# A change to a kernel

A Trainium2 kernel in raw Bass. Each change is traced through the code before it is run; then its result is given, and at the end why.

## The inputs

From the reference program:

~~~python
D_MODEL = 1024
BATCH = 1
SEQ = 512
DEPTH = 1
DEC_BATCH = 8
DEC_SEQ = 8
PAST_LEN = 2048
PAGE_SIZE = 128
R_HEAD_DIM = 64
R_HEADS = D_MODEL // (2 * R_HEAD_DIM)
R_WIDTH = R_HEADS * R_HEAD_DIM
DECAY_LORA = 64
AAA_LORA = 64
GATE_LORA = 128
LNX_EPS = 64e-5
F_HEAD_DIM = 64
F_HEADS = D_MODEL // (2 * F_HEAD_DIM)
F_WIDTH = F_HEADS * F_HEAD_DIM
Q_BLOCK = 128
N_EXPERTS = 64
TOP_K = 6
N_GROUPS = 8
TOPK_GROUPS = 4
EXPERT_FF = 256
SHARED_FF = 256
ROUTED_SCALE = 2.5
NORM_EPS = 1e-6
OFF_R = 0
OFF_K = OFF_R + R_WIDTH
OFF_V = OFF_K + R_WIDTH
OFF_WLO = OFF_V + R_WIDTH
OFF_ALO = OFF_WLO + DECAY_LORA
OFF_GLO = OFF_ALO + AAA_LORA
R_COLS = OFF_GLO + GATE_LORA
OFF_FQ = R_COLS
OFF_FK = OFF_FQ + F_WIDTH
OFF_FV = OFF_FK + F_WIDTH
OFF_FF = OFF_FV + F_WIDTH
OFF_GR = OFF_FF + F_HEADS
OFF_GF = OFF_GR + D_MODEL
IN_COLS = OFF_GF + D_MODEL
kernel_name = 'rwkv7_fox_moe_adaln_step'
F32 = jnp.float32
~~~

The reference program's inputs, by name, type and shape:

~~~text
x_prompt: float32 [1, 512, 1024]
x_sample: float32 [8, 8, 1024]
c_prompt: float32 [1, 1024]
c_sample: float32 [8, 1024]
cache_k: float32 [160, 128, 8, 64]
cache_v: float32 [160, 128, 8, 64]
cache_logf: float32 [160, 128, 8]
page_table: int32 [8, 16]
state_wkv: float32 [8, 8, 64, 64]
state_shift: float32 [8, 1024]
w_ada: float32 [1024, 6144]
b_ada: float32 [6144]
norm1_g: float32 [1024]
w_in: float32 [1024, 5384]
mu_shift: float32 [1792]
w0: float32 [512]
w_w2: float32 [64, 512]
a0: float32 [512]
w_a2: float32 [64, 512]
w_g2: float32 [128, 512]
k_k: float32 [512]
k_a: float32 [512]
r_k: float32 [8, 64]
lnx_w: float32 [512]
lnx_b: float32 [512]
b_f: float32 [8]
w_br_r: float32 [512, 1024]
w_br_f: float32 [512, 1024]
w_out: float32 [1024, 1024]
norm2_g: float32 [1024]
w_router: float32 [1024, 64]
e_bias: float32 [64]
w_exp_gate: float32 [64, 1024, 256]
w_exp_up: float32 [64, 1024, 256]
w_exp_down: float32 [64, 256, 1024]
w_sh_gate: float32 [1024, 256]
w_sh_up: float32 [1024, 256]
w_sh_down: float32 [256, 1024]
normf_g: float32 [1024]
~~~

## The kernel

This version passes the check below. Parts that the changes do not touch are left out, as marked.

~~~python
from contextlib import ExitStack
import numpy as np
import concourse.bass as bass
from concourse import mybir
ALU = mybir.AluOpType
ACT = mybir.ActivationFunctionType
AX = mybir.AxisListType
F32 = mybir.dt.float32
I32 = mybir.dt.int32
U32 = mybir.dt.uint32
D = 1024
DC = D // 128
NP_ = 512
NB = 8
NS = 8
NSM = NB * NS
NT = NP_ + NSM
NTP = NP_ // 128
NTT = NTP + 1
H = 8
HD = 64
W = H * HD
NPAIR = H // 2
RC = 3 * W + 256
RCH = RC // 128
OFQ, OFK, OFV, OFF_, OGR, OGF = RC, RC + W, RC + 2 * W, RC + 3 * W, RC + 3 * W + H, RC + 3 * W + H + D
NCOL = NT + NB
# ... lines 28 to 32 left out
TOPK = 6
EFF = 256
ROUTED_SCALE = 2.5
EPS = 1e-6
LNX_EPS = 64e-5
# ... lines 38 to 40 left out
BIG = 1e30
# ... lines 42 to 50 left out
def tile_rows(i):
    return 128 if i < NTP else NSM
def build(nc, t, o):
    ctx = ExitStack()
    with ctx:
        ARENA = 53156
        arena = ctx.enter_context(nc.sbuf_tensor("arena", [128, ARENA], F32))
        psum = ctx.enter_context(nc.psum_tensor("psum", [128, 8, 512], F32))
        def view(off, *dims):
            n = int(np.prod(dims))
            assert off + n <= ARENA, (off, dims)
            a = arena[:, off:off + n]
            if len(dims) == 2:
                a = a.rearrange("p (a b) -> p a b", a=dims[0])
            elif len(dims) == 3:
                a = a.rearrange("p (a b c) -> p a b c", a=dims[0], b=dims[1])
            return a
# ... lines 68 to 76 left out
        ident, ones = take(128), take(128)
        up_incl, up_strict, low_neg, blk64 = take(128), take(128), take(128), take(128)
        same = take(8, 128)
        level = take(6, 128)
        mask_p, mask_s = take(4, 128), take(4, 128)
        segment = take(NT)
        head0 = at[0]
        head_rows = take(NB, H, NS)
        cP, fold, fold_s = view(head0, DC, 32), view(head0 + 256, 32), view(head0 + 288, NSM)
        head8 = take(H, NS)
        neg_new = take(NB, NSM)
        tri8 = take(NS)
        lower16 = take(128)
        PAR = take(64)
        mu_c = take(RCH)
        w0c, w0n, a0c, kkc, kac, ka1, rkc, lwc, lbc = [take(NPAIR) for _ in range(9)]
        bf_c, eps1, epsx = take(1), take(1), take(1)
        ss, rstd = take(8), take(8)
# ... lines 95 to 97 left out
        cum, fabs, lf_tmp = take(NT), take(NT), take(64)
# ... lines 99 to 105 left out
        hT = take(DC, NCOL)
        PM = take(RCH, NT)
        qT, kT, vtok = take(NPAIR, NT), take(NPAIR, NT), take(NTT, W)
        ring0 = at[0]
        wring = [take(DC, 512) for _ in range(3)]
        wdown = view(ring0 + 5632, 2, D)
        small0 = at[0]
        KK, AA, LW, CC, GG, BV = [take(NPAIR, NT) for _ in range(6)]
# ... lines 114 to 124 stand in the diff
        sqjunk = view(small0 + 4 * 2304, D)
        raw = [view(small0 + 4 * 2304 + k * 600, 1 + NP_ + NB * (NS + 1)) for k in range(2)]
        sstate = view(small0 + 4 * 2304 + 1300, D)[0:NB]
        slot2 = ring0 + 2 * DC * 512
        fT = view(slot2 + 2600, NT)
        ktok = view(slot2, NTT, W)
        lftok = view(slot2 + 2560, NTT, H)
        lora_wa, lora_g = view(small0 + 5 * 2304, W), view(small0 + 5 * 2304 + W, W)
        exp_neg = [view(slot2 + 600 * k, NT) for k in range(2)]
# ... lines 134 to 137 left out
        TM = [[view(ring0 + 1536 + 384 * p, 3, 128) for p in range(NPAIR)],
              [view(PM0 + 12 * NT + 384 * p, 3, 128) for p in range(3)] + [view(small0 - 1024, 3, 128)]]
# ... lines 140 to 146 left out
        eye64 = lf_tmp
        assert TI0 + 4096 <= small0 - 1024
# ... lines 149 to 151 left out
        Pb, PTb = [view(off, 512) for off in (small0 + 5 * 2304, small0 + 5 * 2304 + 512, PM0 + 4096)], [view(small0 + 5 * 2304 + 1024 + 512 * k, 512) for k in range(2)]
        lf_pages, rev = view(small0 + 4 * 2304, PG, H), view(small0 + 4 * 2304 + 1024, H, PG)
        yfT = CC
        vpage = [view(ring0 + 2048 * k, 4, W) for k in range(5)]
        kpage = [view(PM0, 4, W), view(PM0 + 2048, 4, W), view(ring0 + 5 * 2048, 4, W)]
        KTb = [view(PM0 + 4096 + 512 * k, 512) for k in range(6)]
# ... lines 158 to 163 left out
        page_ids = take_small(1).bitcast(I32)
# ... lines 165 to 254 left out
        c_landed, g_landed, x_landed, par_landed = sem("c_landed"), sem("g_landed"), sem("x_landed"), sem("par_landed")
        pool_const, dve_const = sem("pool_const"), sem("dve_const")
        c_exp, c_ready = sem("c_exp"), sem("c_ready")
        ada_ps, ada_cp, ada_bc, ada_out = sem("ada_ps"), sem("ada_cp"), sem("ada_bc"), sem("ada_out")
        ada_rows = sem("ada_rows")
        mod_stored, bc_landed = sem("mod_stored"), sem("bc_landed")
        sq1, ms1, sqrt1, h_ready = sem("sq1"), sem("ms1"), sem("sqrt1"), sem("h_ready")
        tr1, ev1 = sem("tr1"), sem("ev1")
        pj_ps, pj_out = sem("pj_ps"), sem("pj_out")
        mixed = sem("mixed")
        v_ps, v_out, f_act, lf_done = sem("v_ps"), sem("v_out"), sem("f_act"), sem("lf_done")
        shift_out = sem("shift_out")
        kt_ps, lf_out = sem("kt_ps"), sem("lf_out")
        out_sem = sem("out_sem")
        order_dve, order_act, order_pool = sem("order_dve"), sem("order_act"), sem("order_pool")
# ... lines 270 to 306 left out
        def n_items(eng):
            eng.wait_ge(items_stored, 32)
            return eng.value_load(itemD[0:1, 128:129], min_val=2 * ((NT * TOPK) // 128) - 4, max_val=2 * (NE // 2 + (NT * TOPK) // 128) - 4)
# ... lines 310 to 317 left out
        def halves(i):
            return [slice(0, 64), slice(64, 128)][0:tile_rows(i) // 64]
# ... lines 320 to 328 left out
        def _(sp):
            def load(dst, src, s):
                sp.dma_start(dst, src).then_inc(s, 16)
            def store(dst, src, s=out_sem):
# ... lines 333 to 338 stand in the diff
                slot, landed = wring[slot_of[n]], w_landed[slot_of[n]]
                if n >= 3:
                    s, v = block_used(max(m for m in range(n) if slot_of[m] == slot_of[n]))
                    sp.wait_ge(s, v)
                if kind == "ada":
                    src = t['w_ada'].rearrange("(p c) n -> p c n", c=DC)[:, :, 512 * j:512 * j + 512]
                elif kind == "in":
                    a, b = in_cols[j]
                    slot = slot[:, :, 0:b - a]
                    src = t['w_in'].rearrange("(p c) n -> p c n", c=DC)[:, :, a:b]
                elif kind == "gate":
                    src = t['w_in'].rearrange("(p c) n -> p c n", c=DC)[:, :, j:j + 512]
                elif kind == "out":
                    src = t['w_out'].rearrange("(c p) n -> p c n", p=128)[:, :, 512 * j:512 * j + 512]
                elif kind == "shared":
                    slot = slot.rearrange("p c n -> p (c n)")
                    load(slot[:, 0:2048].rearrange("p (c n) -> p c n", c=DC), t['w_sh_gate'].rearrange("(p c) n -> p c n", c=DC), landed)
                    slot, src = slot[:, 2048:4096].rearrange("p (c n) -> p c n", c=DC), t['w_sh_up'].rearrange("(p c) n -> p c n", c=DC)
# ... lines 357 to 377 stand in the diff
            load(lora_wa[64:128], t['w_a2'], lora_landed)
            load(lora_g, t['w_g2'], lora_landed)
            for n in range(10, 14):
                weights(n)
            for i in range(NTT):
                r = tile_rows(i)
# ... lines 384 to 388 left out
                store(vd, vtok[0:r, i, :], kv_stored)
                sp.wait_ge(lf_out, i + 1)
                store(kd, ktok[0:r, i, :], kv_stored)
                store(ld, lftok[0:r, i, :], kv_stored)
            def ada_bias(j):
                load(rows_l[j % 2][64:65], t['b_ada'].rearrange("(a n) -> a n", a=1)[:, 512 * j:512 * j + 512], w_landed[j % 2])
            sp.wait_ge(kv_stored, 16 * 3 * NTT)
            sp.wait_ge(v_ps, NTT + 1)
            store(hD, hT.rearrange("p c n -> p (c n)"), kv_stored)
            ada_bias(4)
            ada_bias(5)
            for j in range(4, 12):
                if j + 2 < 12:
                    weights(8 + j + 2)
# ... lines 403 to 406 left out
                store(modD[:, 512 * j:512 * j + 512], rows_l[j % 2][0:NB + 1], mod_stored)
# ... lines 408 to 472 left out
            for i in range(NTT):
                sp.wait_ge(h_ready, 5 + i + 1)
# ... lines 475 to 485 left out
            def load_down(e, u):
                src = t['w_exp_down'][bass.ds(e, 1)]
# ... lines 488 to 517 left out
            for q, i in enumerate(yk_order):
                r = tile_rows(i)
                src = ykD.rearrange("(t k) d -> t k d", k=8)[128 * i:128 * i + r, 0:TOPK]
                for half in range(2):
# ... lines 522 to 525 left out
                    if q == NTT - 1:
                        load(ykb[n][0:r, :, 512 * half:512 * half + 512], src[:, :, 512 * half:512 * half + 512], landed)
                    elif half == 0:
                        load(ykb[n][0:r], src, landed)
            for q, i in enumerate(yk_order):
                sp.wait_ge(h_ready, 10 + q + 1)
                dst = o['y_prompt'][0, 128 * i:128 * i + 128] if i < NTP else o['y_sample'].rearrange("b t d -> (b t) d")
                store(dst, x1[0:tile_rows(i), i, :])
# ... lines 534 to 546 stand in the diff
                ins.then_inc(order_pool, 1)
                pool.wait_ge(order_pool, n[0])
            def select(dst, pattern, base, mult, op=ALU.is_ge, fill=0.0):
# ... lines 550 to 558 stand in the diff
            select(up_strict, [[1, 128]], -1, -1)
            then(pool.memset(low_neg, 0.0))
            select(low_neg, [[-1, 128]], 0, 1, fill=-BIG)
            then(pool.memset(same.rearrange("p a b -> p (a b)"), 1.0))
            for m in range(7):
                b = 2 ** m
                v = same[:, m, :].rearrange("p (k j) -> p k j", j=b)
                select(v, [[-b, 128 // b], [0, b]], 0, 1)
                select(v, [[b, 128 // b], [0, b]], b - 1, -1)
            then(pool.memset(segment, 1.0))
# ... lines 569 to 576 stand in the diff
                    for g in range(2):
                        if m == 0:
                            pool.wait_ge(at_out, 8 * i + 4 * g + 4)
                        if m == 2:
                            pool.wait_ge(t_add, lv(i, 0, g))
                        elif m > 2:
                            pool.wait_ge(p_ps, lv(i, m - 2, g))
                        elif i > 0:
                            pool.wait_ge(p_ps, lv(i - 1, 4 + m, g))
                        for sl in halves(i):
                            ins = pool.tensor_tensor(ML[g][m % 2][sl], AT[i % 2][sl, 4 * g:4 * g + 4, sl],
                                                     level[sl, m, sl].unsqueeze(1).broadcast_to([64, 4, 64]), ALU.mult)
                        ins.then_inc(ml_done, 1)
            pool.wait_ge(par_landed, 16 * 10)
            pool.wait_ge(yr_done, NPAIR)
            pool.indirect_dma_start(lf_pages.rearrange("g s h -> g (s h)"), None, t['cache_logf'].rearrange("n s h -> n (s h)"),
                                    bass.IndirectOffsetOnAxis(page_ids, 0)).then_inc(lf_landed, 16)
# ... lines 594 to 603 left out
            pool.wait_ge(h_ready, 5 + NTT)
# ... lines 605 to 618 left out
            def gather(item, u, first=False):
# ... lines 620 to 623 left out
                if u == 0:
                    pool.indirect_dma_start(hg[0], None, h2D, bass.IndirectOffsetOnAxis(g_idx[0], 0),
                                            bounds_check=item + (NT - 1), oob_is_err=False).then_inc(hg_landed[0], 16)
                else:
                    pool.indirect_dma_start(hg[1][:, 0:512], None, h2D.rearrange("t (s d) -> (t s) d", s=2), bass.IndirectOffsetOnAxis(g_idx[1], 0),
                                            bounds_check=item + (2 * NT - 1), oob_is_err=False).then_inc(hg_landed[1], 16)
            def scatter(item, u, stored):
# ... lines 631 to 636 left out
                if u == 0:
                    pool.indirect_dma_start(ykD, bass.IndirectOffsetOnAxis(s_idx[0], 0), ye[0], None,
                                            bounds_check=item + (NT * 8 - 1), oob_is_err=False).then_inc(y_stored[0], 16)
                else:
                    pool.indirect_dma_start(ykD.rearrange("t (s d) -> (t s) d", s=2), bass.IndirectOffsetOnAxis(s_idx[1], 0), ye[1][:, 0:512], None,
                                            bounds_check=item + (2 * NT * 8 - 1), oob_is_err=False).then_inc(y_stored[1], 16)
# ... lines 643 to 658 left out
        def _(act):
            n = [0]
            def then(ins):
                n[0] += 1
                ins.then_inc(order_act, 1)
                act.wait_ge(order_act, n[0])
            signalled = {at_ex.name: 32}
            def done(ins, s):
                signalled[s.name] = signalled.get(s.name, 0) + 1
                ins.then_inc(s, 1)
                act.wait_ge(s, signalled[s.name])
# ... lines 670 to 676 stand in the diff
            act.wait_ge(ms1, 1)
            act.activation(rstd, rstd, ACT.Sqrt).then_inc(sqrt1, 1)
            for i in range(NTT + 1):
                T = tile_rows(i) if i < NTT else NB
                for half in range(2):
                    act.wait_ge(tr1, 2 * i + half + 1)
# ... lines 683 to 689 stand in the diff
                a, b = psum[:, 2 * (m % 3), 0:NCOL // 2], psum[:, 2 * (m % 3) + 1, 0:NCOL // 2]
                if m < RCH:
                    if m >= 2:
                        act.wait_ge(mixed, m - 1)
# ... lines 694 to 697 left out
                    act.activation(rs[:, :, 1:], b[:, SPLIT:SPLIT + NSM].rearrange("p (b s) -> p b s", b=NB), ACT.Copy)
                    act.activation(rs[:, :, 0], b[:, SPLIT + NSM:], ACT.Copy).then_inc(pj_out, 1)
                else:
                    k = (m - RCH) % NPAIR
# ... lines 702 to 707 stand in the diff
            act.activation(fT[0:H, NCOL // 2:], psum[0:H, 1, 0:NT - NCOL // 2], ACT.Identity, bias=bf_c[0:H, :]).then_inc(f_act, 1)
            act.wait_ge(f_act, 1)
            then(act.activation(fabs[0:H], fT[0:H], ACT.Abs))
            then(act.activation(fabs[0:H], fabs[0:H], ACT.Exp, scale=-1.0))
            act.activation(fabs[0:H], fabs[0:H], ACT.Ln, bias=1.0).then_inc(f_act, 1)
            act.wait_ge(mixed, RCH)
            done(act.activation(PM[0:64, 12, :], PM[0:64, 12, :], ACT.Tanh), lora_in)
            done(act.activation(PM[:, 13, :], PM[:, 13, :], ACT.Sigmoid), lora_in)
            for q in range(3 * NPAIR):
                act.wait_ge(lora_ps, q + 1)
                p, k = q // 3, q % 3
                for a, b, bank in ((0, NP_, 2 * (q % 3)), (NP_, NT, 2 * (q % 3) + 1)):
                    src = psum[:, bank, 0:b - a]
                    if k == 0:
                        ins = act.activation(LW[:, p, a:b], src, ACT.Sigmoid, bias=w0c[:, p:p + 1])
                    elif k == 1:
                        ins = act.activation(AA[:, p, a:b], src, ACT.Sigmoid, bias=a0c[:, p:p + 1])
                    else:
                        ins = act.activation(GG[:, p, a:b], src, ACT.Copy)
                ins.then_inc(lora_out, 1)
            def ada_part(j):
                act.wait_ge(ada_ps, j + 1)
                if j >= 6:
                    act.wait_ge(ada_bc, j - 1)
                act.activation(part_l[j % 2], psum[:, 6 + j % 2, :], ACT.Copy).then_inc(ada_cp, 1)
            def ada_row(j):
                act.wait_ge(ada_bc, j + 1)
# ... lines 735 to 737 left out
            def kk_root(p):
                act.wait_ge(kk_n2, p + 1)
                act.activation(BV[:, p, 0:NP_], psum[:, 2 * (p % 2), :], ACT.Sqrt)
                act.activation(BV[:, p, NP_:], psum[:, 2 * (p % 2) + 1, 0:NSM], ACT.Sqrt).then_inc(kk_norm, 1)
# ... lines 742 to 778 left out
            def turned(i, pairs):
                T = tile_rows(i)
# ... lines 781 to 784 left out
            for i in range(NTT):
                T = tile_rows(i)
# ... lines 787 to 814 left out
            act.activation(Rb[0:NSM].rearrange("s a b -> s (a b)"), psum[0:NSM, 4, :], ACT.Copy).then_inc(ro_out, 1)
            act.wait_ge(u_ps, NTP + 1)
            act.activation(Ub[0:NSM].rearrange("s a b -> s (a b)"), psum[0:NSM, 3, :], ACT.Copy).then_inc(u_out, 1)
# ... lines 818 to 824 left out
            for p in range(NPAIR):
                act.wait_ge(ln_var, p + 1)
                act.activation(khat[:, p, 0:NP_], psum[:, 4 + 2 * (p % 2), :], ACT.Sqrt, bias=epsx, scale=1.0 / HD)
                act.activation(khat[:, p, NP_:], psum[:, 5 + 2 * (p % 2), 0:NSM], ACT.Sqrt, bias=epsx, scale=1.0 / HD).then_inc(ln_sd, 1)
# ... lines 829 to 852 left out
            def exponents(a, m):
                act.wait_ge(at_mx, 32 + a + 1)
                part = Ssb[a % 2][:, 512 * m:512 * m + 512 + (64 if m == 3 else 0)]
                act.activation(part, part, ACT.Exp, bias=nmx[:, a % 2:a % 2 + 1], accum_out=part_sum[:, a % 2, m:m + 1]).then_inc(at_ex, 1)
# ... lines 857 to 888 left out
            for m in range(DC):
                for k in range(2):
# ... lines 891 to 894 left out
                    b0 = 2 * (j % 4)
                    act.activation(sg[k].rearrange("p (a s) -> p a s", a=2), psum[:, b0:b0 + 2, 0:NT // 2], ACT.Sigmoid).then_inc(mg_sg, 1)
            def turned_h2(i):
                T = tile_rows(i)
                for half in range(2):
                    act.wait_ge(tr1, 12 + 2 * i + half + 1)
                    src = psum[:, 4 + 2 * (i % 2) + half, 0:4 * T].rearrange("p (c s) -> p c s", c=4)
                    act.activation(hT[:, 4 * half:4 * half + 4, 128 * i:128 * i + T], src, ACT.Copy).then_inc(ev1, 1)
            for i in range(NTT):
# ... lines 904 to 909 left out
                act.activation(rstd[0:r, i:i + 1], rstd[0:r, i:i + 1], ACT.Sqrt).then_inc(sqrt1, 1)
# ... lines 911 to 914 left out
            act.activation(score[0:NSM, NTP, :], psum[0:NSM, 3, NTP * NE:NTT * NE], ACT.Sigmoid).then_inc(f_act, 1)
            for i in range(NTT):
                T = tile_rows(i)
# ... lines 918 to 931 left out
            def turned_rows(item, u, first=False):
# ... lines 933 to 935 left out
                if u == 0:
                    act.activation(hgT[0][:, 0:4, :].rearrange("p c s -> p (c s)"), psum[:, 0, :], ACT.Copy).then_inc(ev1, 1)
                else:
                    act.activation(hgT_n[:, 0:2, :].rearrange("p c s -> p (c s)"), psum[:, 0, 0:256], ACT.Copy).then_inc(ev1, 1)
# ... lines 940 to 986 left out
            for q, i in enumerate(yk_order):
                for k in range(2 if q == 0 else 4):
                    ins = act.activation(mix[q][:, k, :], ident, ACT.Copy, scale=wsel[:, i, k:k + 1])
                ins.then_inc(mix_ready, 1)
            def squares(q, half):
                i = yk_order[q]
                r, c = tile_rows(i), slice(512 * half, 512 * half + 512)
                act.wait_ge(x1_done, 10 + 2 * q + half + 1)
                done(act.activation(junk3[0:r], x1[0:r, i, c], ACT.Square, scale=1.0 / 32, accum_out=sq_half[0:r, half, q:q + 1]), sq1)
            def root(q):
                r = tile_rows(yk_order[q])
                act.wait_ge(ms1, 6 + q + 1)
                act.activation(rstd[0:r, q:q + 1], rstd[0:r, q:q + 1], ACT.Sqrt).then_inc(sqrt1, 1)
# ... lines 1000 to 1006 left out
        def _(dve):
            n = [0]
            def then(ins):
                n[0] += 1
                ins.then_inc(order_dve, 1)
                dve.wait_ge(order_dve, n[0])
            signalled = {h_ready.name: NTT, at_oe.name: 16, at_mx.name: 32, lf_done.name: 1}
            def done(ins, s):
                signalled[s.name] = signalled.get(s.name, 0) + 1
                ins.then_inc(s, 1)
                dve.wait_ge(s, signalled[s.name])
            dve.wait_ge(c_exp, 1)
            then(dve.memset(cP.rearrange("p c b -> p (c b)"), 0.0))
            then(dve.tensor_scalar(cE, cE, 1.0, None, ALU.add))
            then(dve.reciprocal(cE, cE))
# ... lines 1022 to 1092 stand in the diff
                dst, dst_s = PM[:, m, 0:NP_], PM[:, m, NP_:].rearrange("p (b s) -> p b s", b=NB)
                rs = r[:, NP_ + 1:].rearrange("p (b s) -> p b s", b=NB)
                dve.tensor_tensor(dst, r[:, 0:NP_], r[:, 1:NP_ + 1], ALU.subtract)
# ... lines 1096 to 1101 stand in the diff
                dve.tensor_copy(vtok[0:r, i, :], psum[0:r, 6 + i % 2, :]).then_inc(v_out, 1)
            dve.wait_ge(f_act, 2)
            dve.scalar_tensor_tensor(fT[0:H], fT[0:H], 0.0, fabs[0:H], ALU.min, ALU.subtract).then_inc(lf_done, 1)
            dve.wait_ge(lf_done, 1)
            dve.tensor_tensor_scan(cum[0:H, 0:NP_], ones[0:H, 0:1].broadcast_to([H, NP_]), fT[0:H, 0:NP_], 0.0, ALU.mult, ALU.add)
            then(dve.tensor_tensor_scan(cum[0:H, NP_:], segment[0:H, NP_:], fT[0:H, NP_:], 0.0, ALU.mult, ALU.add))
            done(dve.tensor_scalar(cum[0:H], cum[0:H], -1.0, None, ALU.mult), lf_done)
            for i in range(NTT):
                r = tile_rows(i)
# ... lines 1111 to 1113 left out
            for p in range(NPAIR):
# ... lines 1115 to 1119 left out
                then(dve.tensor_tensor(c3, c3, c_mid[:, p, :].unsqueeze(2).broadcast_to([128, NTP, 128]), ALU.subtract))
                done(dve.tensor_scalar(KK[:, p, :], PM[:, NPAIR + p, :], kkc[:, p:p + 1], None, ALU.mult), kk_raw)
            for p in range(NPAIR):
# ... lines 1123 to 1128 left out
                then(dve.tensor_scalar(BV[:, p, :], AA[:, p, :], kac[:, p:p + 1], ka1[:, p:p + 1], ALU.mult, ALU.add))
                then(dve.tensor_tensor(k, k, BV[:, p, :], ALU.mult))
                done(dve.scalar_tensor_tensor(BV[:, p, :], r, rkc[:, p:p + 1], k, ALU.mult, ALU.mult), rk_in)
                done(dve.tensor_tensor(LW[:, p, :], CC[:, p, :], LW[:, p, :], ALU.subtract), t1_ready)
# ... lines 1133 to 1144 left out
            def masked_pairs(i, heads):
                T = tile_rows(i)
# ... lines 1147 to 1249 left out
            def past_queries(p):
                if p == 0:
                    dve.wait_ge(ada_bc, 12)
# ... lines 1253 to 1265 left out
            def row_maximum(j):
# ... lines 1267 to 1270 left out
                dve.tensor_reduce(row_mx[:, j % 3:j % 3 + 1], psum[:, j % 3, 0:kw], AX.X, ALU.max, negate=True).then_inc(at_mx, 1)
# ... lines 1272 to 1334 left out
            for m in range(DC):
                for k in range(2):
# ... lines 1337 to 1339 left out
                    b0 = 2 * (j % 4)
# ... lines 1341 to 1348 left out
            def added_out(q):
                i, half = q % NTT, q // NTT
                r, kind = tile_rows(i), i // NTP
# ... lines 1352 to 1357 left out
            for i in range(NTT):
                added_out(NTT + i)
                r, kind = tile_rows(i), i // NTP
                dve.wait_ge(sq1, 5 + i + 1)
                dve.tensor_scalar(rstd[0:r, i:i + 1], ss[0:r, i:i + 1], 1.0 / D, EPS, ALU.mult, ALU.add).then_inc(ms1, 1)
# ... lines 1363 to 1368 left out
            def shared_product(i):
                T = tile_rows(i)
# ... lines 1371 to 1375 left out
            dve.wait_ge(g_landed, 48)
# ... lines 1377 to 1527 left out
            for i in yk_order:
                r, kind = tile_rows(i), i // NTP
                then(dve.tensor_tensor(h2[0:r, i, :], h2[0:r, i, :], g2b[0:r, kind, :], ALU.mult))
                then(dve.tensor_tensor(x1[0:r, i, :], x1[0:r, i, :], h2[0:r, i, :], ALU.add))
            def weighted(q, half):
                i = yk_order[q]
                r, kind, c = tile_rows(i), i // NTP, slice(512 * half, 512 * half + 512)
# ... lines 1535 to 1548 left out
                then(dve.tensor_tensor(acc, acc, g2b[0:r, kind, c], ALU.mult))
                done(dve.tensor_tensor(x, x, acc, ALU.add), x1_done)
            def normed(q):
                i = yk_order[q]
                r = tile_rows(i)
                dve.wait_ge(sq1, 10 + 2 * q + 2)
                dve.scalar_tensor_tensor(rstd[0:r, q:q + 1], sq_half[0:r, 0, q:q + 1], EPS, sq_half[0:r, 1, q:q + 1], ALU.add, ALU.add).then_inc(ms1, 1)
                dve.wait_ge(sqrt1, 6 + q + 1)
                then(dve.reciprocal(rstd[0:r, q:q + 1], rstd[0:r, q:q + 1]))
                dve.scalar_tensor_tensor(x1[0:r, i, :], x1[0:r, i, :], rstd[0:r, q:q + 1], nfb[0:r], ALU.mult, ALU.mult).then_inc(h_ready, 1)
# ... lines 1559 to 1565 left out
        def _(pe):
# ... lines 1567 to 1569 left out
            def ada_products(j, bank, one, bias):
                w = landed(j if j < 4 else 8 + j)
                pe.matmul(psum[0:32, bank, :], one, bias, start=True, stop=False)
                for c in range(DC):
# ... lines 1574 to 1586 stand in the diff
                ada_products(j, 6 + j % 2, ones[64:65, 0:32], rows_l[j % 2][64:65])
            def ada_rows_of(j):
                pe.wait_ge(ada_cp, j + 1)
                if j >= 6:
                    pe.wait_ge(ada_rows, j - 5)
                pe.matmul(psum[0:NB + 1, 4 + j % 2, :], fold[:, 0:NB + 1], part_l[j % 2], start=True, stop=True).then_inc(ada_bc, 1)
# ... lines 1593 to 1606 stand in the diff
                    pe.wait_ge(h_ready, i + 1)
                if i >= 2:
                    pe.wait_ge(ev1, 2 * (i - 1))
                for c in range(DC):
                    src = x_all[0:T, i, c::DC] if i < NTT else sstate[:, c::DC]
# ... lines 1612 to 1621 stand in the diff
                return ins
            m = 0
            for j in range(6):
                w = landed(4 + j)
                a, b = in_cols[j]
                for k in range((b - a) // 128):
                    if m >= 3:
                        pe.wait_ge(pj_out, m - 2)
                    project(m, w[:, :, 128 * k:128 * k + 128], 128, (2 * (m % 3), 2 * (m % 3) + 1)).then_inc(pj_ps, 1)
                    m += 1
            w = landed(10)
            for i in range(NTT):
                r = tile_rows(i)
                if i >= 2:
                    pe.wait_ge(v_out, i - 1)
                for c in range(DC):
                    ins = pe.matmul(psum[0:r, 6 + i % 2, :], hT[:, c, 128 * i:128 * i + r], w[:, c, :], start=(c == 0), stop=(c == DC - 1))
# ... lines 1639 to 1645 stand in the diff
                if i >= 2:
                    pe.wait_ge(lf_out, i - 1)
                for p in range(NPAIR):
                    pe.transpose(psum[0:r, 2 + i % 2, 128 * p:128 * p + 128], kT[:, p, 128 * i:128 * i + r], ident)
                pe.transpose(psum[0:r, 4 + i % 2, 0:H], fT[0:H, 128 * i:128 * i + r], ident[0:H, 0:H]).then_inc(kt_ps, 1)
# ... lines 1651 to 1654 left out
            for q in range(3 * NPAIR):
# ... lines 1656 to 1661 left out
                pe.matmul(psum[:, 2 * (q % 3) + 1, 0:NSM], lhs, rhs[:, NP_:], start=True, stop=True).then_inc(lora_ps, 1)
# ... lines 1663 to 1665 left out
            for p in range(NPAIR):
# ... lines 1667 to 1669 left out
                pe.matmul(psum[:, 2 * (p % 2), :], blk64, BV[:, p, 0:NP_], start=True, stop=True)
                pe.matmul(psum[:, 2 * (p % 2) + 1, 0:NSM], blk64, BV[:, p, NP_:], start=True, stop=True).then_inc(kk_n2, 1)
            def rk_sum(p):
# ... lines 1673 to 1676 left out
                pe.matmul(psum[:, 2 * (p % 2), :], blk64, BV[:, p, 0:NP_], start=True, stop=True)
                pe.matmul(psum[:, 1 + 2 * (p % 2), 0:NSM], blk64, BV[:, p, NP_:], start=True, stop=True).then_inc(rk_ps, 1)
# ... lines 1679 to 1696 left out
            def turned(i, pairs):
                T = tile_rows(i)
# ... lines 1699 to 1707 left out
            def pairwise(i, heads):
                T = tile_rows(i)
# ... lines 1710 to 1869 left out
            for q in range(1 + 2 * NPAIR):
# ... lines 1871 to 1874 left out
                for k in range(4):
                    p = (q - 1) // 2
                    b = 4 * ((q - 1) % 2) + k
                    src = Sst[:, k, :] if q == 0 else rho[:, p, 64 * b:64 * b + 64]
# ... lines 1879 to 1882 left out
            for p in range(NPAIR):
# ... lines 1884 to 1886 left out
                pe.matmul(psum[:, 2 * (p % 2) + 1, 0:NSM], blk64, YT[:, p, NP_:], start=True, stop=True).then_inc(ln_mu, 1)
            for p in range(NPAIR):
# ... lines 1889 to 1892 left out
                pe.matmul(psum[:, 5 + 2 * (p % 2), 0:NSM], blk64, khat[:, p, NP_:], start=True, stop=True).then_inc(ln_var, 1)
# ... lines 1894 to 1896 left out
            def scores(j):
# ... lines 1898 to 1904 left out
                pe.matmul(dst[:, kw - 128:kw], ident, low_neg, start=False, stop=True).then_inc(at_sc, 1)
# ... lines 1906 to 1917 left out
            for j in range(NTP * H):
# ... lines 1919 to 1928 left out
                if j == 11:
                    pe.wait_ge(lf_done, 2 + 1)
                    pe.matmul(psum[:, 7, 0:H], lower16, sum_off[:, 0:H], start=True, stop=True).then_inc(rev_ps, 1)
# ... lines 1932 to 1945 left out
            rows = [slice(32 * p, 32 * p + 32) for p in range(NPAIR)]
# ... lines 1947 to 2005 left out
            def turn_output(b):
# ... lines 2007 to 2009 left out
                pe.transpose(psum[:, 7, 128:256], Osb, ident).then_inc(ot_ps, 1)
# ... lines 2011 to 2030 left out
            for m in range(DC):
                wr, wf = landed(20 + 2 * (m // 4)), landed(21 + 2 * (m // 4))
                c = slice(128 * (m % 4), 128 * (m % 4) + 128)
                for k, (w, col, src, n) in enumerate(((wr, c, hT, DC), (w_brr, slice(128 * m, 128 * m + 128), YT, NPAIR),
                                                      (wf, c, hT, DC), (w_brf, slice(128 * m, 128 * m + 128), yfT, NPAIR))):
                    j = 4 * m + k
                    b0 = 2 * (j % 4)
# ... lines 2038 to 2057 left out
            def turn_h2(i):
                T = tile_rows(i)
                pe.wait_ge(h_ready, 5 + i + 1)
                if i >= 2:
                    pe.wait_ge(ev1, 12 + 2 * (i - 1))
# ... lines 2063 to 2066 left out
            def router(i):
                T = tile_rows(i)
                pe.wait_ge(ev1, 12 + 2 * i + 2)
# ... lines 2070 to 2086 left out
            def shared(i):
                T = tile_rows(i)
# ... lines 2089 to 2120 left out
            def slot_table():
                for j in range(NTT * TOPK):
                    pe.wait_ge(slots_in, j + 1)
                    rows, items, start, stop = row_hot[j % 8], item_hot[j % 8], j == 0, j == NTT * TOPK - 1
# ... lines 2125 to 2137 left out
            def turn_rows(item, u, landed, first=False):
                pe.wait_ge(hg_landed[u], landed)
                if not first:
                    pe.wait_ge(ev1, 22 + item)
# ... lines 2142 to 2149 left out
            def gate_up(item, u, landed, first=False):
                pe.wait_ge(ev1, 22 + item + 1)
# ... lines 2152 to 2233 left out
    arrays, ins, outs = {}, {}, {}
# ... lines 2235 to 2237 left out
        ins[name] = nc.dram_tensor(f"in_{name}", a.shape, _mybir.dt.from_np(a.dtype), kind="ExternalInput").ap()
# ... lines 2239 to 2243 left out
~~~

## The check

Each version is built for the chip and then run in the instruction-level simulator with its race detector on. The run must end, and the outputs must be finite and agree with the reference within bounds. A version can fail by a data race, a semaphore race, a deadlock, NaN or inf, wrong values, a read of memory that it has not written, or a refusal by the build. The simulator fills memory that was never written with NaN and refuses most reads of bytes that still belong to an earlier tile.

## Change 1, to the kernel above

~~~diff
--- before.py
+++ after.py
@@ -114,11 +114,12 @@
         end0 = at[0]
         table = view(end0, 132).bitcast(I32)[0:1]
         x_all = view(small0, NTT, D)
-        bcast = view(small0 + NTT * D, 2, 2, D)
+        shiftT = view(small0 + NTT * D, NB + 1, DC)
         PM0 = CONST + DC * NCOL
         part = [view(PM0 + 512 * k, 512) for k in range(2)]
         bada = view(PM0 + 1024, 2 * D)[0:1]
-        gain1 = view(PM0 + 1024 + 2 * D, D)
+        gain1 = view(PM0 + 1024 + 2 * D, DC)
+        modT = view(PM0 + 1024 + 2 * D + DC, 2, DC, NB + 1)
         QKV0 = PM0 + RCH * NT
         cT = view(QKV0, NB + 1, DC)
         cE = view(QKV0 + 80, NB + 1, DC)
@@ -333,6 +334,8 @@
                 sp.dma_start(dst, src).then_inc(s, 16)
             load(cT[:, 0, :], t['c_prompt'].rearrange("b (p c) -> p (b c)", c=DC), c_landed)
             load(cT[:, 1:NB + 1, :], t['c_sample'].rearrange("b (p c) -> p b c", c=DC), c_landed)
+            load(bada, t['b_ada'].rearrange("(a n) -> a n", a=1)[:, 0:2 * D], g_landed)
+            load(gain1, t['norm1_g'].rearrange("(p c) -> p c", c=DC), g_landed)
             load(table[:, 0:NB * NPG], t['page_table'].rearrange("(a b) g -> a (b g)", a=1), table_landed)
             def weights(n):
                 kind, j = blocks[n]
@@ -357,21 +360,16 @@
                 elif kind == "down":
                     slot, src = wdown, t['w_sh_down'].rearrange("(p c) n -> p c n", c=2)
                 load(slot, src, landed)
-            for n in range(3):
-                weights(n)
-            load(bada, t['b_ada'].rearrange("(a n) -> a n", a=1)[:, 0:2 * D], g_landed)
-            load(gain1, t['norm1_g'].rearrange("(a n) -> a n", a=1).broadcast_to([128, D]), g_landed)
+            weights(0)
             for i in range(NTP):
                 load(x_all[:, i, :], t['x_prompt'][0, 128 * i:128 * i + 128, :], x_landed)
             load(x_all[0:NSM, NTP, :], t['x_sample'].rearrange("b t d -> (b t) d"), x_landed)
             load(sstate, t['state_shift'], x_landed)
-            for n in range(3, 7):
+            for n in range(1, 7):
                 weights(n)
-            sp.wait_ge(h_ready, NTP)
-            store(o['shift_prompt'], x_all[127:128, NTP - 1, :], shift_out)
-            sp.wait_ge(h_ready, NTT)
-            for b in range(NB):
-                store(o['shift_sample'][b:b + 1, :], x_all[8 * b + 7:8 * b + 8, NTP, :], shift_out)
+            sp.wait_ge(ada_out, 4 + DC + 1)
+            store(o['shift_prompt'].rearrange("b (p c) -> p (b c)", c=DC), shiftT[:, 0, :], shift_out)
+            store(o['shift_sample'].rearrange("b (p c) -> p b c", c=DC), shiftT[:, 1:, :], shift_out)
             for n in range(7, 10):
                 weights(n)
             load(lora_wa[0:64], t['w_w2'], lora_landed)
@@ -534,13 +532,6 @@
             sp.wait_ge(out_sem, 16 * 38)
         @block.gpsimd
         def _(pool):
-            params = [(mu_c, 'mu_shift'), (w0c, 'w0'), (a0c, 'a0'), (kkc, 'k_k'), (kac, 'k_a'), (rkc, 'r_k'),
-                      (lwc, 'lnx_w'), (lbc, 'lnx_b')]
-            for dst, name in params:
-                src = t[name] if name != 'r_k' else t[name].rearrange("h d -> (h d)")
-                pool.dma_start(dst, src.rearrange("(c p) -> p c", p=128)).then_inc(par_landed, 16)
-            pool.dma_start(bf_c[0:H, :], t['b_f'].rearrange("(p c) -> p c", c=1)).then_inc(par_landed, 16)
-            pool.dma_start(page_ids, t['page_table'].rearrange("b (g o) -> (b g) o", o=1)).then_inc(par_landed, 16)
             n = [0]
             def then(ins):
                 n[0] += 1
@@ -550,9 +541,17 @@
                 then(pool.affine_select(out=dst, in_=dst, compare_op=op, fill=fill, base=base, pattern=pattern,
                                         channel_multiplier=mult))
             then(pool.memset(ones, 1.0))
+            then(pool.memset(ss, 1.0))
             then(pool.memset(ident, 0.0))
             pool.affine_select(out=ident, in_=ident, compare_op=ALU.not_equal, fill=1.0, base=0, pattern=[[-1, 128]],
                                channel_multiplier=1).then_inc(pool_const, 1)
+            params = [(mu_c, 'mu_shift'), (w0c, 'w0'), (a0c, 'a0'), (kkc, 'k_k'), (kac, 'k_a'), (rkc, 'r_k'),
+                      (lwc, 'lnx_w'), (lbc, 'lnx_b')]
+            for dst, name in params:
+                src = t[name] if name != 'r_k' else t[name].rearrange("h d -> (h d)")
+                pool.dma_start(dst, src.rearrange("(c p) -> p c", p=128)).then_inc(par_landed, 16)
+            pool.dma_start(bf_c[0:H, :], t['b_f'].rearrange("(p c) -> p c", c=1)).then_inc(par_landed, 16)
+            pool.dma_start(page_ids, t['page_table'].rearrange("b (g o) -> (b g) o", o=1)).then_inc(par_landed, 16)
             then(pool.memset(up_incl, 1.0))
             select(up_incl, [[1, 128]], 0, -1)
             then(pool.memset(up_strict, 1.0))
@@ -569,8 +568,8 @@
             then(pool.memset(segment[:, 0:NP_].rearrange("p (i s) -> p i s", s=128)[:, :, 0:1], 0.0))
             then(pool.memset(segment[:, NP_:NT].rearrange("p (i s) -> p i s", s=NS)[:, :, 0:1], 0.0))
             then(pool.memset(mask_s.rearrange("p a b -> p (a b)"), 0.0))
-            then(pool.memset(neg_new.rearrange("p a b -> p (a b)"), -BIG))
-            pool.memset(ss, 1.0).then_inc(pool_const, 1)
+            pool.memset(neg_new.rearrange("p a b -> p (a b)"), -BIG).then_inc(pool_const, 1)
+            pool.wait_ge(pool_const, 2)
             pool.wait_ge(mod_stored, 16 * 8)
             for i in range(NTT):
                 for m in range(min(levels(i), 6)):
@@ -670,7 +669,7 @@
             act.wait_ge(c_landed, 32)
             act.activation(cE, cT, ACT.Exp, scale=-1.0).then_inc(c_exp, 1)
             act.wait_ge(x_landed, 16 * 6)
-            act.wait_ge(pool_const, 2)
+            act.wait_ge(pool_const, 1)
             for i in range(NTT):
                 r = tile_rows(i)
                 done(act.activation(sqjunk[0:r], x_all[0:r, i, :], ACT.Square, accum_out=ss[0:r, i:i + 1]), sq1)
@@ -683,7 +682,6 @@
                     src = psum[:, 2 + 2 * (i % 2) + half, 0:4 * T].rearrange("p (c s) -> p c s", c=4)
                     dst = hT[:, 4 * half:4 * half + 4, :]
                     act.activation(dst[:, :, 128 * i:128 * i + T] if i < NTT else dst[:, :, NT:], src, ACT.Copy).then_inc(ev1, 1)
-            act.wait_ge(shift_out, 16 * (NB + 1))
             act.wait_ge(dve_const, 1)
             for m in range(RCH + 2 * NPAIR):
                 act.wait_ge(pj_ps, m + 1)
@@ -702,6 +700,7 @@
                     dst, scale = (qT, HD ** -0.5) if m < RCH + NPAIR else (kT, 1.0)
                     act.activation(dst[:, k, 0:NCOL // 2], a, ACT.Copy, scale=scale)
                     act.activation(dst[:, k, NCOL // 2:], b[:, 0:NT - NCOL // 2], ACT.Copy, scale=scale).then_inc(pj_out, 1)
+            act.wait_ge(shift_out, 32)
             act.wait_ge(v_ps, 5 + 1)
             act.wait_ge(par_landed, 16 * 10)
             act.activation(fT[0:H, 0:NCOL // 2], psum[0:H, 0, 0:NCOL // 2], ACT.Identity, bias=bf_c[0:H, :])
@@ -1022,71 +1021,74 @@
             dve.tensor_tensor(cP[:, :, 0:NB + 1].rearrange("p c b -> p b c"), cT, cE, ALU.mult).then_inc(c_ready, 1)
             dve.wait_ge(pool_const, 1)
             then(dve.tensor_reduce(fold, ident.rearrange("p (g m) -> p m g", g=4), AX.X, ALU.add))
-            then(dve.tensor_copy(fold_s.rearrange("p (b s) -> p b s", b=NB), fold[:, 1:NB + 1].unsqueeze(2).broadcast_to([128, NB, NS])))
             def ada_part(j):
                 dve.wait_ge(ada_ps, j + 1)
                 if j >= 2:
                     dve.wait_ge(ada_bc, j - 1)
                 dve.tensor_copy(part[j % 2], psum[:, j % 2, :]).then_inc(ada_cp, 1)
-            def ada_wide(j):
+            def ada_turned(j):
                 dve.wait_ge(ada_bc, j + 1)
-                for kind, r in ((0, 128), (1, NSM)):
-                    dst, src = bcast[0:r, kind, j // 2, 512 * (j % 2):512 * (j % 2) + 512], psum[0:r, 2 + 2 * (j % 3) + kind, :]
-                    if j < 2:
-                        ins = dve.tensor_copy(dst, src)
-                    else:
-                        ins = dve.scalar_tensor_tensor(dst, src, 1.0, gain1[0:r, 512 * (j % 2):512 * (j % 2) + 512], ALU.add, ALU.mult)
-                    if kind == 0:
-                        then(ins)
-                done_ada(ins)
-            def done_ada(ins):
-                ins.then_inc(ada_out, 1)
+                rows = slice(64 * (j % 2), 64 * (j % 2) + 64)
+                dst, src = modT[rows, j // 2], psum[rows, 6 + j // 2, 0:DC * (NB + 1)].rearrange("p (c b) -> p c b", c=DC)
+                if j < 2:
+                    ins = dve.tensor_copy(dst, src)
+                else:
+                    ins = dve.scalar_tensor_tensor(dst, src, 1.0, gain1[rows].unsqueeze(2).broadcast_to([64, DC, NB + 1]), ALU.add, ALU.mult)
+                done(ins, ada_out)
             ada_part(0)
             ada_part(1)
-            ada_wide(0)
-            dve.wait_ge(pool_const, 2)
-            for m in range(6):
-                then(dve.tensor_tensor(level[:, m, :], same[:, m + 1, :], same[:, m, :], ALU.subtract))
-                then(dve.tensor_tensor(level[:, m, :], level[:, m, :], up_strict, ALU.mult))
-            for k, m in enumerate((up_strict, up_incl, up_strict, up_incl)):
-                dve.tensor_copy(mask_p[:, k, :], m)
-                then(dve.tensor_tensor(mask_s[:, k, :], m, same[:, 3, :], ALU.mult))
-            then(dve.tensor_copy(blk64, same[:, 6, :]))
-            then(dve.memset(cum, 0.0))
-            then(dve.memset(head8.rearrange("p a b -> p (a b)"), 0.0))
-            then(dve.tensor_copy(head8[0:H], ident[0:H, 0:H].unsqueeze(2).broadcast_to([H, H, NS])))
-            for a in (slice(0, 64), slice(64, 128)):
-                then(dve.tensor_scalar(lf_tmp[a], low_neg[a, a], 1.0 / BIG, 1.0, ALU.mult, ALU.add))
-                then(dve.tensor_tensor(lf_tmp[a], lf_tmp[a], same[a, 3, a], ALU.mult))
-            then(dve.tensor_reduce(tri8, lf_tmp.rearrange("p (k j) -> p j k", j=NS), AX.X, ALU.add))
-            then(dve.tensor_reduce(eye64, ident.rearrange("p (e j) -> p j e", e=2), AX.X, ALU.add))
-            for b in range(NB):
-                dve.tensor_scalar(neg_new[:, b, NS * b:NS * b + NS], tri8, -1.0, BIG, ALU.add, ALU.mult)
-            then(dve.memset(eps1, EPS))
-            then(dve.tensor_scalar(lower16, up_incl, -1.0, 1.0, ALU.mult, ALU.add))
-            then(dve.tensor_tensor(lower16, lower16, same[:, 4, :], ALU.mult))
-            then(dve.memset(epsx, LNX_EPS))
-            dve.wait_ge(par_landed, 16 * 10)
-            then(dve.tensor_scalar(ka1, kac, -1.0, 1.0, ALU.mult, ALU.add))
-            dve.wait_ge(g_landed, 32)
-            ada_part(2)
-            ada_wide(1)
+            ada_turned(0)
+            ada_turned(1)
             dve.wait_ge(sq1, NTT)
             dve.tensor_scalar(rstd, ss, 1.0 / D, EPS, ALU.mult, ALU.add).then_inc(ms1, 1)
             dve.wait_ge(sqrt1, 1)
             then(dve.reciprocal(rstd, rstd))
+            for i in range(NTT):
+                x = x_all[0:tile_rows(i), i, :]
+                dve.tensor_scalar(x, x, rstd[0:tile_rows(i), i:i + 1], None, ALU.mult).then_inc(h_ready, 1)
+            ada_part(2)
+            dve.wait_ge(g_landed, 32)
+            ada_turned(2)
             ada_part(3)
-            ada_wide(2)
-            ada_wide(3)
-            dve.wait_ge(ada_out, 4)
-            for i in range(NTT):
-                r, kind = tile_rows(i), i // NTP
-                x = x_all[0:r, i, :]
-                then(dve.scalar_tensor_tensor(x, x, rstd[0:r, i:i + 1], bcast[0:r, kind, 1, :], ALU.mult, ALU.mult))
-                dve.tensor_tensor(x, x, bcast[0:r, kind, 0, :], ALU.add).then_inc(h_ready, 1)
+            ada_turned(3)
+            dve.wait_ge(ev1, 2 * (NTT + 1))
+            for c in range(DC):
+                hp, hs = hT[:, c, 0:NP_], hT[:, c, NP_:NT].rearrange("p (b s) -> p b s", b=NB)
+                shift, scale = [modT[:, k, c, 1:].unsqueeze(2).broadcast_to([128, NB, NS]) for k in range(2)]
+                then(dve.tensor_tensor(hs, hs, scale, ALU.mult))
+                dve.tensor_scalar(hp, hp, modT[:, 1, c, 0:1], modT[:, 0, c, 0:1], ALU.mult, ALU.add)
+                done(dve.tensor_tensor(hs, hs, shift, ALU.add), ada_out)
+            dve.tensor_copy(shiftT[:, 0, :], hT[:, :, NP_ - 1])
+            done(dve.tensor_copy(shiftT[:, 1:, :].rearrange("p b c -> p c b"), hT[:, :, NP_ + NS - 1:NT:NS]), ada_out)
             for k in range(2):
                 ins = dve.memset(raw[k][:, 0:1], 0.0)
             ins.then_inc(dve_const, 1)
+            def level_mask(m):
+                then(dve.tensor_tensor(level[:, m, :], same[:, m + 1, :], same[:, m, :], ALU.subtract))
+                then(dve.tensor_tensor(level[:, m, :], level[:, m, :], up_strict, ALU.mult))
+            def pair_masks():
+                for k, m in enumerate((up_strict, up_incl, up_strict, up_incl)):
+                    dve.tensor_copy(mask_p[:, k, :], m)
+                    then(dve.tensor_tensor(mask_s[:, k, :], m, same[:, 3, :], ALU.mult))
+                then(dve.tensor_copy(blk64, same[:, 6, :]))
+                then(dve.memset(cum, 0.0))
+                then(dve.memset(head8.rearrange("p a b -> p (a b)"), 0.0))
+                then(dve.tensor_copy(head8[0:H], ident[0:H, 0:H].unsqueeze(2).broadcast_to([H, H, NS])))
+            def head_tables():
+                for a in (slice(0, 64), slice(64, 128)):
+                    then(dve.tensor_scalar(lf_tmp[a], low_neg[a, a], 1.0 / BIG, 1.0, ALU.mult, ALU.add))
+                    then(dve.tensor_tensor(lf_tmp[a], lf_tmp[a], same[a, 3, a], ALU.mult))
+                then(dve.tensor_reduce(tri8, lf_tmp.rearrange("p (k j) -> p j k", j=NS), AX.X, ALU.add))
+                then(dve.tensor_reduce(eye64, ident.rearrange("p (e j) -> p j e", e=2), AX.X, ALU.add))
+            def new_key_masks():
+                for b in range(NB):
+                    dve.tensor_scalar(neg_new[:, b, NS * b:NS * b + NS], tri8, -1.0, BIG, ALU.add, ALU.mult)
+                then(dve.memset(eps1, EPS))
+                then(dve.tensor_scalar(lower16, up_incl, -1.0, 1.0, ALU.mult, ALU.add))
+                then(dve.tensor_tensor(lower16, lower16, same[:, 4, :], ALU.mult))
+                then(dve.memset(epsx, LNX_EPS))
+                dve.wait_ge(par_landed, 16 * 10)
+                then(dve.tensor_scalar(ka1, kac, -1.0, 1.0, ALU.mult, ALU.add))
             for m in range(RCH):
                 dve.wait_ge(pj_out, m + 1)
                 r, mu = raw[m % 2], mu_c[:, m:m + 1]
@@ -1096,6 +1098,16 @@
                 then(dve.tensor_tensor(dst_s, rs[:, :, 0:NS], rs[:, :, 1:], ALU.subtract))
                 dve.scalar_tensor_tensor(dst, dst, mu, r[:, 1:NP_ + 1], ALU.mult, ALU.add)
                 dve.scalar_tensor_tensor(dst_s, dst_s, mu, rs[:, :, 1:], ALU.mult, ALU.add).then_inc(mixed, 1)
+                if m == 0:
+                    dve.wait_ge(pool_const, 2)
+                if 1 <= m < 7:
+                    level_mask(m - 1)
+                elif m == 7:
+                    pair_masks()
+                elif m == 8:
+                    head_tables()
+                elif m == 9:
+                    new_key_masks()
             for i in range(NTT):
                 dve.wait_ge(v_ps, i + 1)
                 r = tile_rows(i)
@@ -1574,13 +1586,12 @@
                     g = c % 4
                     ins = pe.matmul(psum[32 * g:32 * g + 32, bank, :], cP[:, c, :], w[:, c, :], start=(0 < c < 4), stop=(c >= 4))
                 ins.then_inc(ada_ps, 1)
-            def ada_wide(j):
+            def ada_turned(j):
                 pe.wait_ge(ada_cp, j + 1)
-                if j >= 3:
-                    pe.wait_ge(ada_out, j - 2)
-                b0 = 2 + 2 * (j % 3)
-                pe.matmul(psum[:, b0, :], fold[:, 0:1].broadcast_to([128, 128]), part[j % 2], start=True, stop=True)
-                pe.matmul(psum[0:NSM, b0 + 1, :], fold_s, part[j % 2], start=True, stop=True).then_inc(ada_bc, 1)
+                for c in range(DC):
+                    ins = pe.matmul(psum[64 * (j % 2):64 * (j % 2) + 64, 6 + j // 2, (NB + 1) * c:(NB + 1) * (c + 1)], part[j % 2][:, c::DC],
+                                    fold[:, 0:NB + 1], start=True, stop=True)
+                ins.then_inc(ada_bc, 1)
             def ada_late(j):
                 if j >= 6:
                     pe.wait_ge(ada_cp, j - 1)
@@ -1593,14 +1604,14 @@
             pe.wait_ge(c_ready, 1)
             pe.wait_ge(pool_const, 1)
             pe.wait_ge(g_landed, 32)
-            for j in range(4):
+            def ada_early(j):
                 if j >= 2:
                     pe.wait_ge(ada_cp, j - 1)
                 ada_products(j, j % 2, ones[0:1, 0:32], bada[:, 512 * j:512 * j + 512])
-                if j >= 1:
-                    ada_wide(j - 1)
-            ada_wide(3)
-            pe.wait_ge(pool_const, 2)
+            ada_early(0)
+            ada_early(1)
+            ada_turned(0)
+            ada_turned(1)
             for i in range(NTT + 1):
                 T = tile_rows(i) if i < NTT else NB
                 if i < NTT:
@@ -1612,10 +1623,16 @@
                     ins = pe.transpose(psum[:, 2 + 2 * (i % 2) + c // 4, T * (c % 4):T * (c % 4) + T], src, ident[0:T, 0:T])
                     if c % 4 == 3:
                         ins.then_inc(tr1, 1)
+            ada_early(2)
+            ada_turned(2)
+            ada_early(3)
+            ada_turned(3)
+            pe.wait_ge(pool_const, 2)
             pe.wait_ge(ev1, 2 * (NTT + 1))
-            pe.wait_ge(ada_out, 4)
             def project(m, w, M, banks):
                 for c in range(DC):
+                    if m == 0:
+                        pe.wait_ge(ada_out, 4 + c + 1)
                     for k in range(2):
                         ins = pe.matmul(psum[0:M, banks[k], 0:NCOL // 2], w[:, c, :], hT[:, c, NCOL // 2 * k:NCOL // 2 * (k + 1)],
                                         start=(c == 0), stop=(c == DC - 1))
@@ -1639,7 +1656,7 @@
                 ins.then_inc(v_ps, 1)
             w = landed(11)
             pe.wait_ge(pj_out, RCH + 2 * NPAIR)
-            project(0, w[:, :, 0:H], H, (0, 1)).then_inc(v_ps, 1)
+            project(RCH + 2 * NPAIR, w[:, :, 0:H], H, (0, 1)).then_inc(v_ps, 1)
             pe.wait_ge(lf_done, 1)
             for i in range(NTT):
                 r = tile_rows(i)
~~~

### Trace

1. Hunks, in order.
- Views: `bcast` becomes `shiftT` (72 words at small0+5120). `gain1` shrinks to 8 words, and `modT` takes 144 words at PM0+3080.
- SP head: `bada` and `gain1` load early on `g_landed`, with a new gain1 layout.
- SP loads: block 0, then x, then blocks 1..6. Shift stores now come from `shiftT`, after `ada_out` 13, two of them on `shift_out`.
- Pool: the ten parameter DMAs (`par_landed`) move after ident. `ss` is set earlier, and `neg_new` carries the second `pool_const`.
- ACT: waits `pool_const` 1 instead of 2. The `shift_out` wait moves and becomes 32.
- DVE: `ada_turned` replaces `ada_wide` (banks 6 and 7). x is only scaled by rstd, and shift and scale go onto `hT`. Constant building, with the `par_landed` wait, moves into the mix loop.
- PE: `ada_turned`, new order of products and transposes, `ada_out` waits inside `project`.

2. Views. PM spans 14*576 = 8064 words. `part` is 0..1024, `bada` 1024..3072, `gain1` 3072..3080, `modT` 3080..3224. `mixed` output m=0 covers 0..576 and m=5 covers 2880..3456. DVE writes them only after `pj_out`, hence after `pj_ps`, hence after the PE reads of `part` and `bada`. `modT` is read only by DVE, before a `done` wait. `shiftT` (5120..5192) lies in LW (4608..6912), which ACT writes in the lora loop after `act.wait_ge(shift_out, 32)`. Closed.

3. SP counts. `x_landed`: 4+1+1 = 6 loads, 96, as ACT waits. `g_landed`: 2 loads, 32. `shift_out`: 2 stores, 32. `ada_out`: 4 turned + 8 chunks + 1 = 13, as SP waits `4 + DC + 1`. `block_used` is left out; blocks 3..6 depend on PE consuming earlier blocks, and nothing PE needs for blocks 0..3 waits on SP's `ada_out` wait, which comes after `weights(6)`.

4. Is there a cycle between PE and DVE? PE: early0, early1, turned0 (`ada_cp` 1), turned1 (`ada_cp` 2), transposes (`h_ready`, `ev1`), early2, turned2 (`ada_cp` 3), early3, turned3 (`ada_cp` 4). DVE: part0, part1, turned0, turned1, norms and five `h_ready`, part2 (`ada_ps` 3, `ada_bc` 1), turned2 (`ada_bc` 3), part3 (`ada_ps` 4, `ada_bc` 2), turned3, then `ev1` 12. Each wait of PE or DVE on the other is met by an earlier item of the other list; the `ev1` waits are met by ACT's copies, which follow PE's transposes. ACT squares need only x and `pool_const` 1. No cycle.

5. Is the turned layout right? `part[:, c::DC]` gives 64 columns, d = 512j + 8r + c, at output row 64*(j%2)+r. That is p = d//8, which agrees with `x_all[0:T, i, c::DC]` put in hT[p, c]. `fold[:, 0:9]` sums the four groups; columns 9c..9c+9 reach 72. j=0,1 are shift and j=2,3 are 1+scale times gain. Correct.

6. Banks. turned(1) writes bank 6 partitions 64..127 while DVE may read bank 6 partitions 0..63 for turned(0). The Trainium skill's PSUM page says different quadrants of one bank may be accessed at once and ran clean when measured; `first_mm` clears only the quadrants written. Each product is a single `start=True, stop=True` in its own columns, so clearing bits loses nothing. Transposes use banks 2..5. `project(0)` uses banks 0 and 1, whose last DVE read is signalled by `ada_cp` 4, waited in turned3.

7. hT. DVE waits `ev1` 12, so all ACT copies are finished. For c=0 the hs multiply is waited, hp follows, and the hs add signals `ada_out` 5; PE waits 5 before chunk 0 of m=0, and 12 before chunk 7. hp's own completion is covered by a later instruction on the strict-FIFO VectorE. State columns NT.. stay unmodulated, as before. `shiftT` takes column 511 and columns 519, 527, ..., 575: 8 columns for 8 sequences.

8. Pool. `then(pool.memset(ss, 1.0))` finishes before the ident select that gives `pool_const` 1, so ACT's `accum_out` into `ss` is ordered. `neg_new` gives 2 after every earlier `then`. DVE waits 2 at m == 0, before `level_mask(0)` at m == 1. Those tables' DVE users come later on DVE.

9. The removed constant block held `dve.wait_ge(par_landed, 16 * 10)` before the mix loop. Who reads parameters before the new place of that wait? It is now in `new_key_masks`, called at m == 9. The mix loop does `r, mu = raw[m % 2], mu_c[:, m:m + 1]`, and from m=0 on `dve.scalar_tensor_tensor(dst, dst, mu, r[:, 1:NP_ + 1], ALU.mult, ALU.add)`. `mu_c` is written by the first Pool DMA: `pool.dma_start(dst, ...).then_inc(par_landed, 16)`.

10. Does another path order that DMA before m=0? DVE's waits up to there are `c_exp`, `pool_const` 1, `ada_ps`, `ada_bc`, `sq1`, `sqrt1`, `g_landed`, `ev1`, its own semaphores, and `pj_out` 1. `pool_const` 1 is raised by the ident select, which Pool now issues before the DMAs. `pool_const` 2 comes from a memset after them, but issuing a DMA is not its completion: the DMA page says the full semaphore count is what shows that data landed. ACT's visible `par_landed` wait stands after the whole `for m in range(RCH + 2 * NPAIR)` loop, so `pj_out` 1 does not carry it. PE's printed waits before `project(0)` have no `par_landed`. Lines 694 to 697 of ACT are left out; they lie in the raw-copy branch, and nothing printed there needs a parameter.

11. Trips: m=0 reads column 0 with `par_landed` unobserved; m=8 reads column 8 likewise; m=9 reads column 9 and only afterwards waits 160; m=10..13 are ordered. So nine full trips and the tenth read `mu_c` without an order against its DMA write. By time the small DMA has very probably landed long before the projections, so the values would be right; what remains is an unordered write and read of the same SBUF bytes.

12. Others: `kac` is read after the wait at m == 9, and `bf_c` after ACT's own wait. `project(RCH + 2 * NPAIR, ...)` only avoids the m == 0 waits.

13. Forecast: the count, layout and bank checks close. The lost `par_landed` wait ahead of the `mu_c` reads does not depend on a schedule: nothing printed orders the pair. The race detector should report it at the first mix, rather than NaN or wrong values appearing.

Verdict before the run: it fails with a data race (chance of passing: 8 in 100).

### Result

The version failed with a data race.

~~~text
RaceCondition: Single-core race (core 0)
READ(arena) without proper synchronization with prior op WRITE(arena) that updates par_landed to 16, but this READ only waited on par_landed >= 0. The prior op is SDMA packets on SWDGE queue 0 (qPoolDynamic) engines 0,1,2,3,4,5,6,7,8,9,10,11,12,13,14,15 (#0 on engine 0).
Prior Instruction I-2352 :  PL DMACopy out=[dt.float32@arena_set+5448:[[53156, 128], [1, 14], [1, 1]]] in=[dt.float32@in_mu_shift_set:[[1, 128], [128, 14], [1, 1]]] queue=qPoolDynamic mode=Copy oob_is_err=True cce_op=AluOpType.bypass single_packet=False ant_dge_precooked=False  update:S[par_landed]+=16
Current Instruction I-6162 : DVE TensorScalarPtr wait:S[order_dve]>=14 out=[dt.float32@arena_set+11545:[[53156, 128], [1, 512]]] in=[dt.float32@arena_set+11545:[[53156, 128], [1, 512]], dt.float32@arena_set+5448:[[53156, 128], [1, 1]], dt.float32@arena_set+48282:[[53156, 128], [1, 512]]] op0=AluOpType.mult reverse0=False op1=AluOpType.add reverse1=False apply_transpose=False is_tensor_scalar_addr=False is_scalar_tensor_tensor=True is_tensor_tensor_scan=False negate_second_output=False 
~~~

## Trying a fix

Step 9 found it. I-2352 fills `mu_c` (arena+5448) and raises `par_landed` to 16; I-6162, the m=0 mix `scalar_tensor_tensor`, reads +5448 having observed 0. The moved wait must stand before the mix loop again; the constant building can stay inside it.

~~~diff
--- before.py
+++ after.py
@@ -1064,4 +1064,5 @@
                 ins = dve.memset(raw[k][:, 0:1], 0.0)
             ins.then_inc(dve_const, 1)
+            dve.wait_ge(par_landed, 16 * 10)
             def level_mask(m):
                 then(dve.tensor_tensor(level[:, m, :], same[:, m + 1, :], same[:, m, :], ALU.subtract))
@@ -1088,5 +1089,4 @@
                 then(dve.tensor_tensor(lower16, lower16, same[:, 4, :], ALU.mult))
                 then(dve.memset(epsx, LNX_EPS))
-                dve.wait_ge(par_landed, 16 * 10)
                 then(dve.tensor_scalar(ka1, kac, -1.0, 1.0, ALU.mult, ALU.add))
             for m in range(RCH):
~~~

All ten parameter DMAs raise 160, and that full count now precedes every `mu_c` read and the later `kac` read on VectorE. Pool issues these DMAs after its constant for `ident`, with no wait on VectorE before them, so no cycle arises. No count or space changes. The remaining risk is a second fault that stopping at the first mix hid, likely in left-out users of the moved constants. Chance of passing: 88 in 100.

The patched version passed the check.

The run confirms that the full count ahead of the loop closes the reported race and that the check finds no second fault behind it; the patched version was not run on a chip. It cures the fault, and the constant building stays in the loop. The first ten mixes and the constant building between them can no longer run before the parameter copies have landed. The two hunks were tested together.

## Why change 1 failed

The deciding rule is in the Trainium skill's DMA page: only the full semaphore count means that the data has landed. Before the change, `dve.wait_ge(par_landed, 16 * 10)` stood in the constant block ahead of the whole mix loop and protected these reads. A chip has the same missing order and could read stale `mu_c`; the copy has likely landed long before, but nothing guarantees it (not run).

The trace in hindsight. The forecast was right. Steps 9 and 10 decided it, and both hold, as does the recount in step 11; the message confirms m = 0 as the first read reported. Step 3 left `block_used` open, and step 10 rested on printed lines with part of ACT's raw-copy branch left out; the message settles the latter, since the read had observed no count. The patched version's pass settles, for the simulator, the doubts on banks, layout, counts and cycles in steps 2 to 8.

To carry over. When a block of setup work is moved later on an engine, list each wait inside it and find the first reader on that engine of the data it guarded, including readers outside the block, and any reader on another engine that relied on the wait through a later signal. A DMA's issue, or a later compute signal from its issuing engine, does not by itself replace its completion count; the signal does carry it where that engine waited for the count before it signalled.
